# A change to a kernel

A Trainium2 kernel in raw Bass. Each change is traced through the code before it is run; then its result is given, and at the end why.

## The inputs

From the reference program:

~~~python
D_MODEL = 1024
BATCH = 1
SEQ = 1024
DEPTH = 1
SSD_HEADS = 8
SSD_HEAD_DIM = 64
SSD_INNER = SSD_HEADS * SSD_HEAD_DIM
SSD_GROUPS = 2
SSD_STATE = 128
SSD_CONV = 4
SSD_CHUNK = 128
SSD_XBC = SSD_INNER + 2 * SSD_GROUPS * SSD_STATE
DT_MIN = 0.001
DT_MAX = 0.1
MLA_HEADS = 8
MLA_NOPE = 64
MLA_ROPE = 32
MLA_QK = MLA_NOPE + MLA_ROPE
MLA_V = 64
MLA_Q_RANK = 256
MLA_KV_RANK = 128
MLA_INNER = MLA_HEADS * MLA_V
ROPE_THETA = 10000.0
ATTN_BLOCK = 128
MAX_POS_OFFSET = 4096
D_MIX = SSD_INNER + MLA_INNER
IN_SPLITS = (SSD_INNER, SSD_XBC, SSD_HEADS, MLA_Q_RANK, MLA_KV_RANK, MLA_ROPE)
D_IN_PROJ = sum(IN_SPLITS)
MOE_GROUPS = 4
MOE_EXPERTS_PER_GROUP = 8
MOE_EXPERTS = MOE_GROUPS * MOE_EXPERTS_PER_GROUP
MOE_TOP_K = 2
MOE_FF = 256
N_MOD = 6
EPS = 1e-6
kernel_name = "hymba_ssd_mla_hmoe_block"
~~~

The reference program's inputs, by name, type and shape:

~~~text
x: float32 [1, 1024, 1024]
c: float32 [1, 1024]
positions: int32 [1, 1024]
ada_w: float32 [1, 1024, 6144]
ada_b: float32 [1, 6144]
pre_norm_mix: float32 [1, 1024]
post_norm_mix: float32 [1, 1024]
pre_norm_ffn: float32 [1, 1024]
post_norm_ffn: float32 [1, 1024]
w_in: float32 [1, 1024, 1960]
conv_w: float32 [1, 4, 1024]
conv_b: float32 [1, 1024]
dt_bias: float32 [1, 8]
a_log: float32 [1, 8]
d_skip: float32 [1, 8]
ssd_norm: float32 [1, 512]
q_norm: float32 [1, 256]
w_uq: float32 [1, 256, 8, 96]
kv_norm: float32 [1, 128]
w_ukv: float32 [1, 128, 8, 128]
mla_out_norm: float32 [1, 512]
w_out: float32 [1, 1024, 1024]
w_group_router: float32 [1, 1024, 4]
b_group_router: float32 [1, 4]
w_expert_router: float32 [1, 1024, 32]
b_expert_router: float32 [1, 4, 8]
w_gate: float32 [1, 32, 1024, 256]
w_up: float32 [1, 32, 1024, 256]
w_down: float32 [1, 32, 256, 1024]
~~~

## The kernel

This version passes the check below. Parts that the changes do not touch are left out, as marked.

~~~python
import math
from contextlib import ExitStack
import numpy as np
import concourse.bass as bass
from concourse import mybir
F32 = mybir.dt.float32
BF16 = mybir.dt.bfloat16
I32 = mybir.dt.int32
ALU = mybir.AluOpType
ACT = mybir.ActivationFunctionType
AX_X = mybir.AxisListType.X
P = 128
# ... lines 13 to 18 left out
def hybrid_block(nc, x, c, positions, ada_w, ada_b, pre_norm_mix, post_norm_mix, pre_norm_ffn,
# ... lines 20 to 22 left out
    _, T, D = x.shape
    NT = T // P
# ... lines 25 to 38 left out
    HR = ROPE // 2
    QC = RQ // P
    REST = H + RQ + RKV + ROPE
    NG, EPG = b_expert_router.shape[1:]
    E = NG * EPG
# ... lines 44 to 46 left out
    HALF = 512
# ... lines 48 to 50 left out
    with ctx:
        def sem(name):
            return ctx.enter_context(nc.semaphore(name))
        at = [(nc.sbuf_base + 31) // 32 * 32]
# ... lines 55 to 60 left out
        ones = keep("ones", [P, P])
        tri = keep("tri", [P, P])
        tri_lt = keep("tri_lt", [P, P])
        iota_row = keep("iota_row", [P, P])
# ... lines 65 to 69 left out
        B2 = keep("B2", [P, D])
# ... lines 71 to 76 left out
        FRONT = at[0]
# ... lines 78 to 103 left out
        HT = P // 2
        RING = 6
        NTILE = (E + 2 * T // HT) // 2
        assert 2 * NTILE <= P
        idx_i = keep("idx_i", [P, NTILE], I32)
        dst_i = keep("dst_i", [P, NTILE], I32)
        v_tab = keep("v_tab", [P, 2, NT])
# ... lines 111 to 114 left out
        REGION = at[0]
        def place(name, off, shape, dt=F32):
            return nc.alloc_sbuf_tensor_at(name, shape, dt, offset=REGION + off)
        W_IN_B = KC * w_in.shape[2] * 4
        R_A = 0
# ... lines 120 to 122 left out
        R_U = R_Z + NT * IN_SSD * 4
        LAT = REST - H
        R_S = R_U + NT * LAT * 4
        R_END = R_S + 24576
# ... lines 127 to 143 left out
        junk = place("junk", R_END, [P, D])
# ... lines 145 to 181 left out
        cat_T = [place(f"cat_T{i}", o, [P, KC, P]) for i, o in enumerate((R_A + 90112, R_S))]
        h2 = [big(f"h2_{i}", R_U + 4096 * i) for i in range(2)]
        x2 = [big(f"x2_{i}", R_S + 4096 * (i + 1)) for i in range(2)]
        y_sc = big("y_sc", R_S + 12288)
        h2_rows = nc.dram_tensor("h2_rows", [T, D], F32).ap()
        y_rows = nc.dram_tensor("y_rows", [2 * T, D], F32).ap()
        x2_rows = nc.dram_tensor("x2_rows", [T, D], F32).ap()
        w_r = place("w_r", SLIM + 14 * 256, [P, KC, NG + E])
        fold = place("fold", R_U + 4096, [P, KC, P])
        fold_r = place("fold_r", R_U + 4096, [P, KC, NG + E])
        LANE = HT
        front = lambda name, off, shape: nc.alloc_sbuf_tensor_at(name, shape, F32, offset=FRONT + off)
        logits = front("logits", 0, [P, NT, NG + E])
# ... lines 195 to 201 stand in the diff
        rank, high, lane = (front(f"rank{i}", 3904 + 64 * i, [P, 2, NT]) for i in range(3))
# ... lines 203 to 210 stand in the diff
        picked = place("picked", R_S + 20480, [P, 2, NT, E])
# ... lines 212 to 221 stand in the diff
        assert len(W_OFF) == RING and all(o % 32 == 0 for o in W_OFF) and E * 4 == 128
        UNIT = 8
# ... lines 224 to 229 left out
        xg_T = [nc.alloc_sbuf_tensor_at(f"xg_T{i}", [P, KC, P], F32, offset=SPENT + 4096 * i) for i in range(2)]
        y_e = [place(f"y_e{i}", R_A + 24576 + 4096 * i, [P, D]) for i in range(2)]
        near_gu = place("near_gu", R_RT, [P, 2, KC * FF])
        near_dn = [nc.alloc_sbuf_tensor_at(f"near_dn{i}", [P, D], F32, offset=o) for i, o in enumerate((SPENT + 8192, FRONT))]
# ... lines 234 to 243 left out
        PS = ctx.enter_context(nc.psum_tensor("PS", [P, 8, HALF], F32))
        BANK = [PS[:, i, :] for i in range(8)]
        def on_pe(t):
            return sum(1 for v in PE_TILES if v < t)
        def pe_sum(t):
            n = PE_TILES.index(t) % 4 * 2
            return PS[:, n:n + 2, :].rearrange("p a n -> p (a n)")
        NAMES = """c_loaded small_loaded masks_made x_loaded0 x_loaded1 x_loaded2 x_loaded3 x_loaded4 x_loaded5 x_loaded6 x_loaded7
# ... lines 252 to 259 left out
            ssd_diag ssd_off ssd_state ssd_cbm ssd_arg ssd_xd ssd_xsk ssd_m ssd_y1 ssd_prev ssd_b ssd_exp
            ssd_xds ssd_prevd ssd_y ssd_offr fold_pool fold_pe fold_dve w_out_loaded ssd_ysum y_sq_done cat_done catT_done catT_act catT_dve yo_done
            yo_sq y_out x_res_loaded0 x_res_loaded1 x2_done x2_sq h2_half h2_done h2_stored0 h2_stored1 h2T_done
            h2T_act h2T_dve lg_done lg_read w_r_loaded rt_both w_loaded0 w_loaded1 w_loaded2 w_loaded3 w_loaded4 w_loaded5 pool_step dve_step""".split()
        S = {n: sem(n) for n in NAMES}
# ... lines 265 to 271 stand in the diff
            hT_dve unit_done unit_act unit_dve z_done z_read rest_done rest_read conv_done conv_silu consts_T
            consts_read kpe_step kpe_spread cn_done cT_done cT_read rope_step kn_done kn_act kn_dve qn_done qn_act qn_dve
            kpeT_done kpe_act kpe_dve kpe_copied pad_zeroed qpe_done qpeT_done qpe_act qpe_dve v_done v_read w_up_loaded trig_done c_sq_done angle_done""".split()
        S.update({new: S[old] for new, old in zip(LATE, EARLY, strict=False)})
        assert len(LATE) <= len(EARLY)
# ... lines 277 to 293 left out
        QUAD = NT // 2
# ... lines 295 to 309 left out
        def _(sp):
# ... lines 311 to 357 left out
            sp.dma_start(w_r[:, :, 0:NG], w_group_router[0].rearrange("(p k) n -> p k n", k=KC)).then_inc(S["w_r_loaded"], 16)
            sp.dma_start(w_r[:, :, NG:], w_expert_router[0].rearrange("(p k) n -> p k n", k=KC)).then_inc(S["w_r_loaded"], 16)
# ... lines 360 to 368 left out
        def _(pool):
            def link(ins):
                pool_steps[0] += 1
                ins.then_inc(S["pool_step"], 1)
                pool.wait_ge(S["pool_step"], pool_steps[0])
# ... lines 374 to 417 left out
            pool.tensor_tensor(f(dt_abs), f(dt_abs), f(dt_x), ALU.subtract).then_inc(S["dt_pos"], 1)
# ... lines 419 to 451 left out
        def _(act):
# ... lines 453 to 493 left out
            act.dma_start(rb_row[:, 0:NG], rows(b_group_router[0])).then_inc(S["small_loaded"], 16)
            act.dma_start(rb_row[:, NG:], rows(b_expert_router[0].rearrange("g e -> (g e)"))).then_inc(S["small_loaded"], 16)
# ... lines 496 to 583 left out
        def _(dve):
            step = step_dve
            def mark(ins):
                step[0] += 1
                ins.then_inc(S["dve_step"], 1)
                return step[0]
            def link(ins):
                dve.wait_ge(S["dve_step"], mark(ins))
# ... lines 592 to 599 left out
            def ada_chunk(n):
# ... lines 601 to 603 left out
                if k == 0:
                    if part > 1:
                        dve.wait_ge(S["mod_summed"], 4 * (part - 1))
                    ins = dve.tensor_scalar(acc[:, :], buf[:, :], c_act[:, 0:1], None, ALU.mult)
                else:
                    ins = dve.scalar_tensor_tensor(acc[:, :], buf[:, :], c_act[:, k:k + 1], acc[:, :],
                                                   ALU.mult, ALU.add)
                ins.then_inc(S["ada_step"], 1)
# ... lines 612 to 662 left out
            wide = [P, NT, HR]
# ... lines 664 to 678 left out
            def mod_rows(part):
                dve.wait_ge(S["rows_loaded"], 48)
                first, second = ((G1, B2), (A2, G2))[part - 1]
                for q in range(4):
# ... lines 683 to 685 left out
                    if part == 1 and q >= 2:
                        ins = dve.tensor_copy(o, b)
                    elif part == 2 and q < 2:
                        ins = dve.scalar_tensor_tensor(o, b, 1.0, o, ALU.add, ALU.mult)
                    else:
                        ins = dve.tensor_tensor(o, b, o, ALU.mult)
                    ins.then_inc(S["mod_rows_ready"], 1)
# ... lines 693 to 710 left out
            def conv(ct):
# ... lines 712 to 719 left out
                for j in range(PAD):
                    ins = dve.scalar_tensor_tensor(o, xbc[:, ct, j:j + T], w(j), o, ALU.mult, ALU.add)
                    if j < PAD - 1:
                        link(ins)
                ins.then_inc(S["conv_done"], 1)
# ... lines 725 to 743 left out
            def rotate(x1, x2, cs, sn, o1, o2, tmp, step, before):
# ... lines 745 to 747 left out
                dve.wait_ge(step, before + 4)
                dve.tensor_tensor(o1, tmp[0], tmp[1], ALU.subtract).then_inc(step, 1)
# ... lines 750 to 790 left out
            for st in range(UNITS + 5):
# ... lines 792 to 802 left out
                for q in range(GROUPS):
# ... lines 804 to 809 left out
                    if st == last_unit(q) + 5:
                        p, t0 = q // 2, (1 - q % 2) * QUAD
# ... lines 812 to 1055 left out
        def by_head(v, n):
            return v.unsqueeze(2).to_broadcast([P, v.shape[1], n])
# ... lines 1058 to 1062 left out
        def load_gate_up(eng, e, r):
            eng.dma_start(w_gu[r][:, 0, :, :], wg_v[e]).then_inc(S[f"w_loaded{r}"], 16)
            eng.dma_start(w_gu[r][:, 1, :, :], wu_v[e]).then_inc(S[f"w_loaded{r}"], 16)
        def load_down(eng, e, r):
            eng.dma_start(w_dn[r][:, :, :], wd_v[e]).then_inc(S[f"w_loaded{r}"], 16)
        def load_expert(eng, e, r):
            load_gate_up(eng, e, r)
# ... lines 1070 to 1075 stand in the diff
                                    bass.IndirectOffsetOnAxis(ap=idx_i[:, n:n + 1], axis=0),
                                    bounds_check=T - 1, oob_is_err=False).then_inc(S[f"xg_loaded{n % 2}"], 16)
        def steps(eng, run):
            eng.wait_ge(S["pairs_made"], 1)
            n_steps = eng.snap(eng.value_load(free_i[0:1, E - 1:E], min_val=1, max_val=NTILE))
            run(0, STEPS)
            with eng.If(n_steps > STEPS):
                run(STEPS, NTILE)
        def slot_of(eng, m):
            a = eng.value_load(pair_i[m:m + 1, 0:1], min_val=0, max_val=max(W_OFF) // (4 * UNIT))
# ... lines 1086 to 1091 stand in the diff
                def load_x(t):
                    if t >= 2:
                        sp.wait_ge(S["h2_half"], t - 1)
                        sp.wait_ge(S["h2T_done"], t - 1)
                        sp.wait_ge(S[f"x2_stored{t % 2}"], 16 * (t // 2))
                    sp.dma_start(x2[t % 2][:, :], x[0, t * P:(t + 1) * P, :]).then_inc(S[f"x_res_loaded{t % 2}"], 16)
                sp.dma_start(w_out_sb[:, :, :], w_out[0].rearrange("(p k) n -> p k n", k=KC)).then_inc(S["w_out_loaded"], 16)
# ... lines 1099 to 1104 stand in the diff
                    sp.dma_start(h2_rows[t * P:(t + 1) * P, :], h2[t % 2][:, :]).then_inc(S[f"h2_stored{t % 2}"], 16)
                    if t + 2 < NT:
                        load_x(t + 2)
                    if t == NT - 3:
                        sp.wait_ge(S["ssd_y"], NT)
                        load_expert(sp, 0, 0)
                        sp.wait_ge(S["cat_done"], NT)
                        load_expert(sp, 1, 1)
                        load_expert(sp, 2, 2)
                    if t == NT - 2:
# ... lines 1115 to 1126 stand in the diff
                def last_step(e):
# ... lines 1128 to 1133 stand in the diff
                    landed(e - 2)
                    used = last_step(e - RING)
# ... lines 1136 to 1138 left out
                    load_gate_up(sp, e, r)
                    sp.wait_ge(S["dn_done"], used)
                    load_down(sp, e, r)
                landed(E - 2)
                landed(E - 1)
                used = last_step(E - RING + 2)
# ... lines 1145 to 1156 left out
            def _(pool):
# ... lines 1158 to 1171 left out
                def gated_y(ch):
                    y = y_part[ch % 2][:, :]
                    pool.wait_ge(S["ssd_y1"], ch + 1)
                    pool.wait_ge(S["ssd_xsk"], ch + 1)
# ... lines 1176 to 1178 left out
                for t in range(-3, NT):
                    if tile(t):
                        inverse_root(pool, 5, t, S["yo_sq"], t + 1, 1, "rstd_yo")
# ... lines 1182 to 1184 left out
                        decayed(t + 3)
                    if tile(t + 2):
# ... lines 1187 to 1195 stand in the diff
                    pool.wait_ge(S[f"h2_stored{u}"], 16 * NT // 2)
                pool.wait_ge(S["idx_read"], 1)
                gather(pool, 0)
# ... lines 1199 to 1204 stand in the diff
                                            y_e[b][:, :], None,
                                            bounds_check=2 * T - 1, oob_is_err=False).then_inc(S[f"ye_stored{b}"], 16)
                def run(lo, hi):
                    for n in range(lo, hi):
# ... lines 1209 to 1211 left out
                        if n >= lo + 3:
                            scatter(n - 3)
                    for n in range(hi - 3, hi):
                        scatter(n)
                    for b in range(2):
                        pool.wait_ge(S[f"ye_stored{b}"], 16 * len(range(b, hi, 2)))
# ... lines 1218 to 1222 left out
            def _(pe):
# ... lines 1224 to 1226 left out
                pe.matmul(BANK[7][:, 0:NH], ones[:, :], adt_f, start=True, stop=True).then_inc(S["cums_done"], 1)
                pe.wait_ge(S["fold_pool"], 1)
                pe.matmul(BANK[5][:, 0:NG + E], ones[:, :], fold_r[:, 0, :], start=True, stop=True).then_inc(S["fold_pe"], 1)
                def busy(bank, n):
                    for _ in range(n):
                        pe.matmul(BANK[bank][:, 0:P], ident[:, :], ones[:, :], start=True, stop=True)
# ... lines 1233 to 1242 left out
                def turned(ch):
# ... lines 1244 to 1248 left out
                    if ch:
                        pe.wait_ge(S["ssd_b"], ch)
                        pe.wait_ge(S["ssd_cbm"], ch)
# ... lines 1252 to 1257 left out
                def states(ch):
# ... lines 1259 to 1265 left out
                    if ch < NT - 1:
                        pe.wait_ge(S["ssd_b"], ch + 1)
                        pe.wait_ge(S["ssd_xsk"], ch + 1)
# ... lines 1269 to 1296 left out
                def project(t, m0, m1):
                    for m in range(m0, m1):
                        j, k = m // KC, m % KC
# ... lines 1300 to 1310 stand in the diff
                def h2_T_of(t):
                    pe.wait_ge(S["x2_done"], t + 1)
# ... lines 1313 to 1319 left out
                def route(t):
                    pe.wait_ge(S["h2T_act"], t + 1)
                    pe.wait_ge(S["h2T_dve"], t + 1)
                    for k in range(KC):
                        last = pe.matmul(BANK[4][:, 0:NG + E], h2_T[:, k, :], w_r[:, k, :], start=(k == 0), stop=(k == KC - 1))
                    last.then_inc(S["lg_done"], 1)
                for t in range(-3, NT):
# ... lines 1327 to 1364 left out
                    if 0 <= t < NT - 2:
                        h2_T_of(t)
# ... lines 1367 to 1394 stand in the diff
                    for k in range(KC // 2) if lower else range(KC // 2, KC):
                        last = pe.transpose(BANK[k // 4][:, k % 4 * P:(k % 4 + 1) * P], x_g[n % 2][:, k::KC], ident[:, :])
# ... lines 1397 to 1399 left out
                def gate_up(n, w):
# ... lines 1401 to 1409 left out
                    for s_ in range(2):
# ... lines 1411 to 1417 left out
                        last.then_inc(S["gu_done" if s_ else "gate_done"], 1)
# ... lines 1419 to 1470 left out
            def _(act):
# ... lines 1472 to 1475 left out
                def b_of(ch):
# ... lines 1477 to 1479 left out
                    act.activation(b_tok[ch % 2][:, :], BANK[1][:, 0:G * P], ACT.Copy).then_inc(S["ssd_b"], 1)
# ... lines 1481 to 1484 left out
                def y_squares(t):
# ... lines 1486 to 1489 left out
                    act.activation(junk[:, 0:INNER], y_mla[:, t, :], ACT.Square, scale=INNER ** -0.5,
# ... lines 1491 to 1493 left out
                    act.activation(junk[:, 0:IN_SSD], zs[:, t, :], ACT.Square, scale=IN_SSD ** -0.5,
                                   accum_out=stat[:, 3, t:t + 1]).then_inc(S["y_sq_done"], 1)
                def cat_half(t):
                    act.wait_ge(S["catT_done"], t + 1)
                    if t >= 2:
                        act.wait_ge(S["yo_done"], t - 1)
                    for k in range(KC // 2):
                        last = act.activation(cat_T[t % 2][:, k, :], BANK[4][:, k * P:(k + 1) * P], ACT.Copy, scale=cat_gain[:, k:k + 1])
                    last.then_inc(S["catT_act"], 1)
                def out_square(t):
                    act.wait_ge(S["yo_done"], t + 1)
# ... lines 1505 to 1511 stand in the diff
                    act.wait_ge(S["yo_sq"], t + 1)
                    act.wait_ge(S["y_sq_done"], min(2 * (t + 3), 2 * NT))
                    act.activation(junk[:, :], x2[t % 2][:, :], ACT.Square, scale=D ** -0.5,
                                   accum_out=stat[:, 6, t:t + 1]).then_inc(S["x2_sq"], 1)
                def h2T_half(t):
                    act.wait_ge(S["h2T_done"], t + 1)
                    if t:
                        act.wait_ge(S["lg_done"], t)
                    act.activation(h2_T[:, 0:KC // 2, :], BANK[4].rearrange("p (k n) -> p k n", n=P), ACT.Copy)\
                        .then_inc(S["h2T_act"], 1)
# ... lines 1522 to 1541 left out
                act.wait_ge(S["route_act"], 1)
                act.activation(g_ex[:, :, :], g_ex[:, :, :], ACT.Exp).then_inc(S["router_exp"], 1)
                act.wait_ge(S["route_act"], 2)
                act.activation(e2[:, :], e2[:, :], ACT.Exp).then_inc(S["router_exp"], 1)
# ... lines 1546 to 1552 left out
                def silu(n):
                    b = n % 2
                    act.wait_ge(S["gate_done"], n + 1)
# ... lines 1556 to 1612 left out
            def _(dve):
                def link(ins):
                    step_dve[0] += 1
                    ins.then_inc(S["dve_step"], 1)
                    dve.wait_ge(S["dve_step"], step_dve[0])
# ... lines 1618 to 1623 left out
                dve.tensor_tensor(flat(dec_out), flat(tot), flat(acs), ALU.subtract).then_inc(S["cums_read"], 1)
                dve.wait_ge(S["fold_pe"], 1)
                dve.tensor_tensor(rb_row[:, :], BANK[5][:, 0:NG + E], rb_row[:, :], ALU.add).then_inc(S["fold_dve"], 1)
# ... lines 1627 to 1633 left out
                def xsk_of(ch):
                    if ch >= 2:
                        dve.wait_ge(S["ssd_ysum"], ch - 1)
                    dve.tensor_tensor(heads(xsk[ch % 2][:, :]), heads(BANK[0]), by_head(dsk[:, :], HD), ALU.mult)\
                        .then_inc(S["ssd_xsk"], 1)
                def cb_of(ch):
                    dve.wait_ge(S["ssd_b"], ch + 1)
                    dve.tensor_tensor(cb[ch % 2][:, :, :], BANK[1][:, G * P:2 * G * P].rearrange("p (g l) -> p g l", g=G),
                                      tri[:, :].unsqueeze(1).to_broadcast([P, G, P]), ALU.mult).then_inc(S["ssd_cbm"], 1)
# ... lines 1643 to 1648 left out
                def masked(ch, g):
                    if g == 0:
                        dve.wait_ge(S["ssd_cbm"], ch + 1)
# ... lines 1652 to 1663 left out
                def state_of(ch):
                    dve.wait_ge(S["ssd_state"], ch + 1)
                    if ch:
                        dve.wait_ge(S["ssd_prevd"], ch)
                        dve.wait_ge(S["ssd_off"], ch)
                        ins = dve.tensor_tensor(state[:, :], BANK[0], state_d[:, :], ALU.add)
                    else:
                        ins = dve.tensor_copy(state[:, :], BANK[0])
                    ins.then_inc(S["ssd_prev"], 1)
                def y_diag(ch):
                    y = y_part[ch % 2][:, :]
                    dve.wait_ge(S["ssd_diag"], ch + 1)
                    if ch:
                        dve.wait_ge(S["ssd_offr"], ch)
                        ins = dve.tensor_tensor(y, BANK[3], y, ALU.add)
                    else:
                        ins = dve.tensor_copy(y, BANK[3])
                    ins.then_inc(S["ssd_y1"], 1)
                def joined(t):
                    dve.wait_ge(S["rstd_y"], t + 1)
# ... lines 1684 to 1688 left out
                def cat_half(t):
                    dve.wait_ge(S["catT_done"], t + 1)
                    if t >= 2:
                        dve.wait_ge(S["yo_done"], t - 1)
                    dve.tensor_tensor(cat_T[t % 2][:, KC // 2:, :], BANK[5].rearrange("p (k n) -> p k n", n=P),
                                      cat_gain[:, KC // 2:].unsqueeze(2).to_broadcast([P, KC // 2, P]), ALU.mult)\
# ... lines 1695 to 1701 stand in the diff
                    dve.wait_ge(S["y_out"], t + 1)
                    dve.wait_ge(S[f"x_res_loaded{t % 2}"], 16 * (t // 2 + 1))
                    dve.tensor_tensor(x2[t % 2][:, :], y_sc[:, :], x2[t % 2][:, :], ALU.add).then_inc(S["x2_done"], 1)
                def h2_of(t):
                    dve.wait_ge(S["rstd_x2"], t + 1)
                    if t >= 2:
# ... lines 1708 to 1716 stand in the diff
                        dve.wait_ge(S["lg_done"], t)
                    dve.tensor_copy(h2_T[:, KC // 2:, :], BANK[5].rearrange("p (k n) -> p k n", n=P))\
                        .then_inc(S["h2T_dve"], 1)
                def logits_of(t):
                    dve.wait_ge(S["lg_done"], t + 1)
                    dve.wait_ge(S["rstd_x2"], t + 1)
                    dve.scalar_tensor_tensor(logits[:, t, :], BANK[4][:, 0:NG + E], rstd[:, 6, t:t + 1], rb_row[:, :], ALU.mult, ALU.add)\
                        .then_inc(S["lg_read"], 1)
                def choose(t):
                    dve.wait_ge(S["lg_read"], t + 1)
                    lg = logits[:, t, 0:NG]
                    link(dve.tensor_reduce(g_max[:, t:t + 1], lg, AX_X, ALU.max))
                    link(dve.scalar_tensor_tensor(g_code[:, :], lg, g_max[:, t:t + 1], rev[:, 0:NG], ALU.is_equal, ALU.mult))
# ... lines 1730 to 1733 left out
                    link(dve.max(top8[:, t, :], lm[:, :]))
                    link(dve.max_index(at8[:, :], top8[:, t, :], lm[:, :]))
                    link(dve.tensor_copy(cand[:, 0:2], at8[:, 0:2]))
                    for j in range(2):
                        ins = dve.tensor_scalar(picked[:, j, t, :], iota_row[:, 0:E], cand[:, j:j + 1], None, ALU.is_equal)
                    link(ins)
                    ins = dve.tensor_tensor(both[:, t, :], picked[:, 0, t, :], picked[:, 1, t, :], ALU.add)
                    if t < NT - 1:
                        link(ins)
                        ins = dve.tensor_tensor(before[:, t + 1, :], before[:, t, :], both[:, t, :], ALU.add)
                    ins.then_inc(S["rt_both"], 1)
                def own_rank(t0, t1, b):
                    n = t1 - t0
                    rk = BANK[b][:, 0:n * E].rearrange("p (t e) -> p t e", e=E)
                    for j in range(2):
# ... lines 1749 to 1770 stand in the diff
                        y_diag(t + 2)
                    if tile(t + 3):
                        xd_of(t + 3)
                    if t == -1:
# ... lines 1775 to 1786 stand in the diff
                        arg_of(t + 3, 0)
                        cb_of(t + 3)
# ... lines 1789 to 1796 stand in the diff
                    if tile(t + 2) and t >= -1:
                        cat_half(t + 2)
# ... lines 1799 to 1806 left out
                    if t == -1:
                        dve.memset(before[:, 0, :], 0.0)
                        for j in range(2):
                            dve.tensor_scalar(v_tab[:, j, :], tok_id[:, :], 2.0, float(1 + j), ALU.mult, ALU.add)
                        dve.tensor_scalar(rev[:, :], iota_row[:, 0:E], -1.0, 64.0, ALU.mult, ALU.add).then_inc(S["rev_made"], 1)
                    if 1 <= t < NT - 1:
# ... lines 1813 to 1855 stand in the diff
                link(ins)
                link(dve.tensor_scalar(upto, incl, tok_id[:, 0:1], None, ALU.is_le))
                link(dve.tensor_reduce(he_f, upto, AX_X, ALU.add))
                link(dve.tensor_scalar(he_f, he_f, float(E - 1), None, ALU.min))
                link(dve.scalar_tensor_tensor(off_hit, iota_row[:, 0:E], he_f, off_row, ALU.is_equal, ALU.mult))
                link(dve.tensor_reduce(off_f, off_hit, AX_X, ALU.add))
# ... lines 1862 to 1865 left out
                dve.wait_ge(S["h2_done"], NT)
                dve.tensor_scalar(free_i[:, :], free_i[:, :], 1, None, ALU.logical_shift_right).then_inc(S["pairs_made"], 1)
                dve.wait_ge(S["router_exp"], 2)
                link(dve.tensor_reduce(g_sum[:, :], g_ex[:, :, :], AX_X, ALU.add))
                link(dve.scalar_tensor_tensor(den[:, :], e2[:, :], 1.0, g_sum[:, :], ALU.add, ALU.mult))
# ... lines 1871 to 1966 left out
~~~

## The check

Each version is built for the chip and then run in the instruction-level simulator with its race detector on. The run must end, and the outputs must be finite and agree with the reference within bounds. A version can fail by a data race, a semaphore race, a deadlock, NaN or inf, wrong values, a read of memory that it has not written, or a refusal by the build. The simulator fills memory that was never written with NaN and refuses most reads of bytes that still belong to an earlier tile.

## Change 1, to the kernel above

~~~diff
--- before.py
+++ after.py
@@ -195,7 +195,7 @@
         both = front("both", 1152, [P, NT, E])
         before = front("before", 2176, [P, NT, E])
         lm, cand = (front(f"lm{i}", 3200 + 128 * i, [P, E]) for i in range(2))
-        g_max, m1, m2 = (front(f"top{i}", 3584 + 32 * i, [P, NT]) for i in range(3))
+        g_max = front("top0", 3584, [P, NT])
         code = front("code", 3680, [P, 1])
         g_code, g_mask = (front(f"g_code{i}", 3712 + 32 * i, [P, NG]) for i in range(2))
         rev = front("rev", 3776, [P, E])
@@ -203,8 +203,7 @@
         g_ex = front("g_ex", 4096, [P, NT, NG])
         g_sum, e2, den = (front(f"den{i}", 4224 + 32 * i, [P, NT]) for i in range(3))
         top8 = front("top8", 4320, [P, NT, 8])
-        at8 = nc.alloc_sbuf_tensor_at("at8", [P, 8], mybir.dt.uint32, offset=FRONT + 4320 + 256)
-        print(at[0], FRONT, REGION)
+        at8 = nc.alloc_sbuf_tensor_at("at8", [P, 8], mybir.dt.uint32, offset=FRONT + 4576)
         R_RT = R_A + 161792
         R_XG = R_RT + 16384
         lane_oh = place("lane_oh", R_S + 16384, [P, 2, NT, LANE])
@@ -212,10 +211,13 @@
         prod = place("prod", R_S + 22528, [P, 2, NT, E])
         half_oh = place("half_oh", R_S + 12288, [P, 2, NT, 2 * NTILE])
         late = lambda name, i, shape: place(name, R_S + 4096 + 128 * i, shape)
-        n_half, base_t, zero32, incl, upto, off_row, off_hit = (late(f"late{i}", i, [P, E])[:, :] for i in range(7))
+        n_half, base_t, near32, incl, upto, off_row, off_hit = (late(f"late{i}", i, [P, E])[:, :] for i in range(7))
         he_f, off_f = (late(f"he{i}", 7 + i, [P, 1])[:, :] for i in range(2))
         base_j, half_j = (late(f"base_j{i}", 9 + i, [P, 2, NT]) for i in range(2))
-        put_f = place("put_f", R_S + 4096 + 128 * 11, [P, 2, NTILE])
+        put_f = place("put_f", R_S + 4096 + 128 * 11, [P, NTILE])
+        put_i = place("put_i", R_S + 4096 + 128 * 11, [P, NTILE], I32)
+        SLOT_PARTS = ((0, 0, NT), (1, 0, NT // 2), (1, NT // 2, NT))
+        assert 4 * T <= 2 ** 23 and T & (T - 1) == 0
         HID_BANK = (4, 7)
         assert FF == FC * P and FC == len(HID_BANK)
         W_OFF = [R_A + 32768, R_A + 57344, R_A + 112640, R_A + 88064, R_A, R_A + 137216]
@@ -265,7 +267,7 @@
         LATE = """tx_done tx_act tx_dve gu_done silu_done hid_done th_done th_read dn_done ye_act ye_dve ye_stored0
             ye_stored1 w_ready w_here tx_half x2_stored0 x2_stored1 x2_back near_gu_act near_gu_dve near_dn_act near_dn_dve pair_step pairs_made xg_loaded0 xg_loaded1 ya_scaled ysum_done ysum_sq o_scaled o_done o_stored yg_loaded0 yg_loaded1 yg_loaded2
             yg_loaded3 yg_loaded4 yg_loaded5 yg_loaded6 yg_loaded7 moe_stored w_diag ysum_pe
-            rstd_y rstd_yo rstd_x2 rank_early rev_made gate_done router_exp route_act ranks_done slots_done idx_done idx_read""".split()
+            rstd_y rstd_yo rstd_x2 rank_early rev_made gate_done router_exp route_act ranks_done slots_done idx_done idx_read dst_read""".split()
         EARLY = """x_loaded0 x_loaded1 win_x_loaded0 win_rest_loaded ada_loaded0 ada_loaded1 first_loaded2 ada_row_loaded
             first_loaded0 first_loaded1 first_loaded3 first_loaded4 first_loaded5 first_loaded6 first_loaded7 first_copied first_turned
             c_ready ada_step acc_ready mod1_ready mod_rows_ready mod_summed sq_done xn_done xT_done hT_act
@@ -1070,6 +1072,7 @@
             load_down(eng, e, r)
         EB = NG
         ROUND = float(2 ** 23)
+        FAR = 1.5 * ROUND
         STEPS = 23
         def gather(pool, n):
             pool.indirect_dma_start(x_g[n % 2][:, :], None, h2_rows,
@@ -1086,6 +1089,8 @@
             return ring[:, bass.ds(a, SLOT), :].rearrange("p a b -> p (a b)")
         def tile(t):
             return 0 <= t < NT
+        def out_bank(t):
+            return 0 if t == NT - 1 else 6
         with nc.Block() as block:
             @block.sync
             def _(sp):
@@ -1099,6 +1104,9 @@
                 load_x(0)
                 load_x(1)
                 for t in range(NT):
+                    if t == NT - 1:
+                        sp.wait_ge(S["yo_done"], NT)
+                        load_gate_up(sp, 4, 4)
                     sp.wait_ge(S["x2_done"], t + 1)
                     sp.dma_start(x2_rows[t * P:(t + 1) * P, :], x2[t % 2][:, :]).then_inc(S[f"x2_stored{t % 2}"], 16)
                     sp.wait_ge(S["h2_done"], t + 1)
@@ -1115,12 +1123,7 @@
                         sp.wait_ge(S["catT_done"], NT)
                         sp.wait_ge(S["yo_done"], NT - 1)
                         load_expert(sp, 3, 3)
-                sp.wait_ge(S["yo_done"], NT)
-                load_expert(sp, 4, 4)
-                sp.wait_ge(S["lg_done"], NT)
-                sp.wait_ge(S["h2_stored0"], 16 * NT // 2)
-                sp.wait_ge(S["h2_stored1"], 16 * NT // 2)
-                load_expert(sp, 5, 5)
+                load_down(sp, 4, 4)
                 def landed(e):
                     sp.wait_ge(S[f"w_loaded{e % RING}"], 3 * 16 * (e // RING + 1))
                     sp.sem_inc(S["w_ready"], 1)
@@ -1128,6 +1131,10 @@
                     return sp.value_load(free_i[0:1, e:e + 1], min_val=1, max_val=NTILE)
                 for e in range(RING - 2):
                     landed(e)
+                sp.wait_ge(S["lg_done"], NT)
+                sp.wait_ge(S["xg_loaded0"], 16)
+                sp.wait_ge(S["xg_loaded1"], 16)
+                load_expert(sp, 5, 5)
                 sp.wait_ge(S["pairs_made"], 1)
                 for e in range(RING, E):
                     r = e % RING
@@ -1187,9 +1194,6 @@
                         inverse_root(pool, 3, t + 2, S["y_sq_done"], 2 * (t + 3), 2, "rstd_y")
                     if tile(t):
                         inverse_root(pool, 6, t, S["x2_sq"], t + 1, 1, "rstd_x2")
-                    if t == NT - 1:
-                        pool.wait_ge(S["h2_half"], NT)
-                        pool.tensor_tensor(h2[t % 2][:, :], h2[t % 2][:, :], B2[:, :], ALU.add).then_inc(S["h2_done"], 1)
                     if 0 < t + 3 < NT - 1:
                         carried(t + 3)
                 for u in range(2):
@@ -1199,6 +1203,8 @@
                 gather(pool, 1)
                 def scatter(n):
                     b = n % 2
+                    if n == 0:
+                        pool.wait_ge(S["dst_read"], 1)
                     pool.wait_ge(S["ye_act"], n + 1)
                     pool.wait_ge(S["ye_dve"], n + 1)
                     pool.indirect_dma_start(y_rows, bass.IndirectOffsetOnAxis(ap=dst_i[:, n:n + 1], axis=0),
@@ -1300,11 +1306,15 @@
                         if m == 0:
                             pe.wait_ge(S["catT_act"], t + 1)
                             pe.wait_ge(S["catT_dve"], t + 1)
-                            if t:
+                            if t == NT - 1:
+                                pe.wait_ge(S["ssd_xsk"], NT)
+                                pe.wait_ge(S["ssd_b"], NT)
+                                pe.wait_ge(S["ssd_cbm"], NT)
+                            elif t:
                                 pe.wait_ge(S["y_out"], t)
                             else:
                                 pe.wait_ge(S["cums_read"], 2)
-                        last = pe.matmul(BANK[6 + j], cat_T[t % 2][:, k, :],
+                        last = pe.matmul(BANK[out_bank(t) + j], cat_T[t % 2][:, k, :],
                                          w_out_sb[:, k, j * HALF:(j + 1) * HALF], start=(k == 0), stop=(k == KC - 1))
                         if m == 2 * KC - 1:
                             last.then_inc(S["yo_done"], 1)
@@ -1367,28 +1377,29 @@
                     if tile(t + 1):
                         project(t + 1, 14, 16)
                 pe.wait_ge(S["rt_both"], NT - 1)
-                pe.matmul(BANK[1][:, 0:(NT - 1) * E], tri_lt[:, :], both[:, 0:NT - 1, :].rearrange("p t e -> p (t e)"), start=True, stop=False)
-                pe.matmul(BANK[1][:, 0:(NT - 1) * E], ones[:, :], before[:, 0:NT - 1, :].rearrange("p t e -> p (t e)"), start=False, stop=True)\
+                pe.matmul(BANK[2][:, 0:(NT - 1) * E], tri_lt[:, :], both[:, 0:NT - 1, :].rearrange("p t e -> p (t e)"), start=True, stop=False)
+                pe.matmul(BANK[2][:, 0:(NT - 1) * E], ones[:, :], before[:, 0:NT - 1, :].rearrange("p t e -> p (t e)"), start=False, stop=True)\
                     .then_inc(S["rank_early"], 1)
-                busy(2, 20)
+                pe.wait_ge(S["y_out"], NT - 1)
+                busy(7, 18)
                 h2_T_of(NT - 1)
-                busy(2, 4)
+                busy(7, 4)
                 route(NT - 1)
-                busy(2, 21)
+                busy(7, 16)
                 pe.wait_ge(S["rt_both"], NT)
                 pe.matmul(BANK[2][:, 0:E], ones[:, :], before[:, NT - 1, :], start=True, stop=False)
                 pe.matmul(BANK[2][:, 0:E], ones[:, :], both[:, NT - 1, :], start=False, stop=True)
                 pe.matmul(BANK[3][:, 0:E], tri_lt[:, :], both[:, NT - 1, :], start=True, stop=False)
                 pe.matmul(BANK[3][:, 0:E], ones[:, :], before[:, NT - 1, :], start=False, stop=True).then_inc(S["ranks_done"], 1)
                 busy(5, 24)
-                for j in range(2):
-                    pe.wait_ge(S["slots_done"], j + 1)
-                    for t in range(NT):
+                for i, (j, t0, t1) in enumerate(SLOT_PARTS):
+                    pe.wait_ge(S["slots_done"], i + 1)
+                    for t in range(t0, t1):
                         for u in range(2):
                             last = pe.matmul(BANK[6][u * LANE:(u + 1) * LANE, 0:NTILE], lane_oh[:, j, t, :], half_oh[:, j, t, u::2],
                                              start=(j == 0 and t == 0), stop=(j == 1 and t == NT - 1))
                 last.then_inc(S["idx_done"], 1)
-                busy(5, 36)
+                busy(5, 26)
                 def tokens_T(n, lower):
                     if lower:
                         pe.wait_ge(S[f"xg_loaded{n % 2}"], 16 * (n // 2 + 1))
@@ -1505,7 +1516,7 @@
                     act.wait_ge(S["y_sq_done"], min(2 * (t + 2), 2 * NT))
                     if t:
                         act.wait_ge(S["x2_sq"], t)
-                    act.activation(junk[:, :], PS[:, 6:8, :].rearrange("p a n -> p (a n)"),
+                    act.activation(junk[:, :], PS[:, out_bank(t):out_bank(t) + 2, :].rearrange("p a n -> p (a n)"),
                                    ACT.Square, scale=D ** -0.5, accum_out=stat[:, 5, t:t + 1]).then_inc(S["yo_sq"], 1)
                 def x2_square(t):
                     act.wait_ge(S["x2_done"], t + 1)
@@ -1695,7 +1706,7 @@
                         .then_inc(S["catT_dve"], 1)
                 def scaled_out(t):
                     dve.wait_ge(S["rstd_yo"], t + 1)
-                    yb = PS[:, 6:8, :].rearrange("p a n -> p (a n)")
+                    yb = PS[:, out_bank(t):out_bank(t) + 2, :].rearrange("p a n -> p (a n)")
                     dve.scalar_tensor_tensor(y_sc[:, :], yb, rstd[:, 5, t:t + 1], G1[:, :], ALU.mult, ALU.mult)\
                         .then_inc(S["y_out"], 1)
                 def x2_of(t):
@@ -1708,9 +1719,9 @@
                         dve.wait_ge(S[f"h2_stored{t % 2}"], 16 * (t // 2))
                     dve.scalar_tensor_tensor(h2[t % 2][:, :], x2[t % 2][:, :], rstd[:, 6, t:t + 1], A2[:, :], ALU.mult, ALU.mult)\
                         .then_inc(S["h2_half"], 1)
-                    if t < NT - 1:
-                        dve.wait_ge(S["h2_half"], t + 1)
-                        dve.tensor_tensor(h2[t % 2][:, :], h2[t % 2][:, :], B2[:, :], ALU.add).then_inc(S["h2_done"], 1)
+                def shifted(t):
+                    dve.wait_ge(S["h2_half"], t + 1)
+                    dve.tensor_tensor(h2[t % 2][:, :], h2[t % 2][:, :], B2[:, :], ALU.add).then_inc(S["h2_done"], 1)
                 def h2T_half(t):
                     dve.wait_ge(S["h2T_done"], t + 1)
                     if t:
@@ -1749,22 +1760,21 @@
                         ins = dve.tensor_tensor(prod[:, j, t0:t1, :], picked[:, j, t0:t1, :], rk, ALU.mult)
                     link(ins)
                     link(dve.tensor_reduce(rank[:, :, t0:t1], prod[:, :, t0:t1, :], AX_X, ALU.add))
+                def own_lane(t0, t1):
                     r, hi, lo = (v[:, :, t0:t1] for v in (rank, high, lane))
-                    link(dve.tensor_scalar(hi, r, 1.0 / HT, 0.4921875, ALU.mult, ALU.subtract))
-                    link(dve.tensor_scalar(hi, hi, 1.5 * ROUND, None, ALU.add))
-                    link(dve.tensor_scalar(lo, hi, 1.5 * ROUND, -float(HT), ALU.subtract, ALU.mult))
-                    link(dve.tensor_tensor(lo, lo, r, ALU.add))
-                def lanes(t0, t1):
-                    n = t1 - t0
+                    link(dve.tensor_scalar(hi, r, HT / 2 - 0.5, FAR * HT, ALU.subtract, ALU.add))
+                    link(dve.scalar_tensor_tensor(lo, hi, FAR * HT, r, ALU.subtract, ALU.subtract, reverse1=True))
+                EARLY_T = NT - 1
+                def lanes(j):
+                    link(dve.tensor_tensor(lane_oh[:, j, 0:EARLY_T, :], iota_row[:, 0:LANE].unsqueeze(1).to_broadcast([P, EARLY_T, LANE]),
+                                           lane[:, j, 0:EARLY_T].unsqueeze(2).to_broadcast([P, EARLY_T, LANE]), ALU.is_equal))
+                def lane_values(j):
+                    link(dve.tensor_tensor(lane_oh[:, j, 0:EARLY_T, :], lane_oh[:, j, 0:EARLY_T, :],
+                                           v_tab[:, j, 0:EARLY_T].unsqueeze(2).to_broadcast([P, EARLY_T, LANE]), ALU.mult))
+                def last_lanes(t):
                     for j in range(2):
-                        ins = dve.tensor_tensor(lane_oh[:, j, t0:t1, :], iota_row[:, 0:LANE].unsqueeze(1).to_broadcast([P, n, LANE]),
-                                                lane[:, j, t0:t1].unsqueeze(2).to_broadcast([P, n, LANE]), ALU.is_equal)
-                    link(ins)
-                def lane_values(t0, t1):
-                    n = t1 - t0
-                    for j in range(2):
-                        ins = dve.tensor_tensor(lane_oh[:, j, t0:t1, :], lane_oh[:, j, t0:t1, :],
-                                                v_tab[:, j, t0:t1].unsqueeze(2).to_broadcast([P, n, LANE]), ALU.mult)
+                        ins = dve.tensor_scalar(lane_oh[:, j, t, :], iota_row[:, 0:LANE], lane[:, j, t:t + 1], v_tab[:, j, t:t + 1],
+                                                ALU.is_equal, ALU.mult)
                     link(ins)
                 for t in range(-3, NT):
                     if tile(t + 2):
@@ -1775,12 +1785,15 @@
                         cat_half(0)
                     if t == NT - 1:
                         dve.wait_ge(S["rank_early"], 1)
-                        own_rank(0, NT - 1, 1)
+                        own_rank(0, NT - 1, 2)
                     if tile(t):
                         scaled_out(t)
                         x2_of(t)
                     if t == NT - 1:
-                        lanes(0, NT - 1)
+                        own_lane(0, NT - 1)
+                        lanes(0)
+                        h2T_half(t)
+                        lanes(1)
                     if 1 <= t < NT - 1:
                         logits_of(t - 1)
                     if tile(t + 3):
@@ -1789,8 +1802,11 @@
                         xsk_of(t + 3)
                     if tile(t + 2) and t >= -1:
                         joined(t + 2)
+                    if t == NT - 2:
+                        h2T_half(t)
                     if 0 <= t < NT - 1:
                         h2_of(t)
+                        shifted(t)
                     if tile(t + 3):
                         arg_of(t + 3, 1)
                         masked(t + 3, 0)
@@ -1813,43 +1829,43 @@
                         if t == 1:
                             dve.wait_ge(S["rev_made"], 1)
                         choose(t - 1)
-                    if tile(t):
+                    if 0 <= t < NT - 2:
                         h2T_half(t)
                     if t == NT - 2:
                         logits_of(t)
                         choose(t)
                 h2_of(NT - 1)
+                lane_values(0)
                 logits_of(NT - 1)
                 choose(NT - 1)
                 wide = lambda v, n: v[:, :].unsqueeze(2).to_broadcast([P, NT, n])
-                dve.tensor_tensor(g_ex[:, :, :], logits[:, :, 0:NG], wide(g_max, NG), ALU.subtract).then_inc(S["route_act"], 1)
-                dve.tensor_tensor(e2[:, :], top8[:, :, 1], top8[:, :, 0], ALU.subtract).then_inc(S["route_act"], 1)
-                lane_values(0, NT - 1)
+                shifted(NT - 1)
+                lane_values(1)
                 dve.wait_ge(S["x2_stored0"], 16 * NT // 2)
-                dve.memset(zero32, 0.0)
+                dve.memset(near32, -FAR)
                 dve.wait_ge(S["ranks_done"], 1)
                 link(dve.tensor_scalar(n_half, BANK[2][:, 0:E], 1.0, 1.0 / HT, ALU.max, ALU.mult))
-                link(dve.tensor_scalar(n_half, n_half, 0.49, ROUND, ALU.add, ALU.add))
-                link(dve.tensor_scalar(n_half, n_half, -ROUND, None, ALU.add))
-                link(dve.tensor_tensor_scan(incl, n_half, zero32, 0.0, ALU.add, ALU.add))
+                link(dve.tensor_scalar(n_half, n_half, 0.49, FAR, ALU.add, ALU.add))
+                link(dve.tensor_tensor_scan(incl, n_half, near32, 0.0, ALU.add, ALU.add))
                 link(dve.tensor_tensor(base_t, incl, n_half, ALU.subtract))
                 own_rank(NT - 1, NT, 3)
-                lanes(NT - 1, NT)
-                lane_values(NT - 1, NT)
+                own_lane(NT - 1, NT)
+                last_lanes(NT - 1)
                 flat2 = lambda v: v[:, :, :].rearrange("p j t -> p (j t)")
                 link(dve.tensor_tensor(prod[:, :, :, :].rearrange("p j t e -> p (j t) e"), picked[:, :, :, :].rearrange("p j t e -> p (j t) e"),
                                        base_t.unsqueeze(1).to_broadcast([P, 2 * NT, E]), ALU.mult))
                 link(dve.tensor_reduce(flat2(base_j), prod[:, :, :, :].rearrange("p j t e -> p (j t) e"), AX_X, ALU.add))
-                link(dve.scalar_tensor_tensor(flat2(half_j), flat2(high), -1.5 * ROUND, flat2(base_j), ALU.add, ALU.add))
-                for j in range(2):
-                    dve.tensor_tensor(half_oh[:, j, :, :], iota_row[:, 0:2 * NTILE].unsqueeze(1).to_broadcast([P, NT, 2 * NTILE]),
-                                      half_j[:, j, :].unsqueeze(2).to_broadcast([P, NT, 2 * NTILE]), ALU.is_equal)\
+                link(dve.scalar_tensor_tensor(flat2(half_j), flat2(high), 1.0 / HT, flat2(base_j), ALU.mult, ALU.add))
+                for j, t0, t1 in SLOT_PARTS:
+                    dve.tensor_tensor(half_oh[:, j, t0:t1, :], iota_row[:, 0:2 * NTILE].unsqueeze(1).to_broadcast([P, t1 - t0, 2 * NTILE]),
+                                      half_j[:, j, t0:t1].unsqueeze(2).to_broadcast([P, t1 - t0, 2 * NTILE]), ALU.is_equal)\
                         .then_inc(S["slots_done"], 1)
                 dve.wait_ge(S["idx_done"], 1)
-                link(dve.tensor_scalar(put_f[:, 0, :], BANK[6][:, 0:NTILE], 0.0, float(2 * T + 1), ALU.is_equal, ALU.mult))
-                link(dve.scalar_tensor_tensor(put_f[:, 1, :], BANK[6][:, 0:NTILE], -1.0, put_f[:, 0, :], ALU.add, ALU.add))
-                link(dve.tensor_copy(dst_i[:, :], put_f[:, 1, :]))
-                dve.tensor_scalar(idx_i[:, :], dst_i[:, :], 1, None, ALU.logical_shift_right).then_inc(S["idx_read"], 1)
+                link(dve.tensor_scalar(put_f[:, :], BANK[6][:, 0:NTILE], ROUND - 1.0, None, ALU.add))
+                dve.tensor_scalar(idx_i[:, :], put_i[:, :], 1, 2 * T - 1, ALU.logical_shift_right, ALU.bitwise_and).then_inc(S["idx_read"], 1)
+                dve.tensor_scalar(dst_i[:, :], put_i[:, :], 4 * T - 1, None, ALU.bitwise_and).then_inc(S["dst_read"], 1)
+                dve.tensor_tensor(g_ex[:, :, :], logits[:, :, 0:NG], wide(g_max, NG), ALU.subtract).then_inc(S["route_act"], 1)
+                dve.tensor_tensor(e2[:, :], top8[:, :, 1], top8[:, :, 0], ALU.subtract).then_inc(S["route_act"], 1)
                 dve.tensor_scalar(free_i[:, :], incl, 1.0, None, ALU.add).then_inc(S["pair_step"], 1)
                 for i, o in enumerate(W_OFF):
                     ins = dve.memset(off_row[:, i::RING], float(o // (4 * UNIT)))
~~~

### Trace

1. The diff, in order.
 - Front names: `m1`, `m2` go, `g_max` keeps offset 3584, `at8` keeps 4320 + 256 = 4576, and a print goes.
 - Late area: `zero32` becomes `near32`; `put_f` becomes `[P, NTILE]` with int alias `put_i`; `SLOT_PARTS` is new.
 - Semaphores and constants: `dst_read`, `FAR`, `out_bank` (tile 7 in banks 0/1, others in 6/7).
 - SP: expert 4 is split into gate/up before the last x2 store and down after the loop. Expert 5 now follows four `landed` calls and waits on `lg_done` and both `xg_loaded`.
 - Pool: the last B2 add goes; `scatter(0)` waits `dst_read`.
 - PE: the last `project` waits change, early ranks move to bank 2, busy work moves to bank 7, and the slot matmuls run in three parts.
 - ACT/DVE: output reads use `out_bank`. `shifted`, `own_lane`, `lanes(j)`, `lane_values(j)` and `last_lanes` are new, and `h2T_half` moves earlier for tiles 6 and 7.
 - Tail: scan, half index and slot decoding are rewritten; `g_ex` and `e2` move after the index.

2. Sizes. T=1024, NT=8, E=32, HT=64, so NTILE = (32 + 2048/64)/2 = 32. `put_f` takes 128 bytes at R_S+5504, inside the x2[0] area R_S+4096..8192. `dve.wait_ge(S["x2_stored0"], 16 * NT // 2)`, which is 64, precedes the first late write. Both views have 4-byte elements and one address. The link after `put_f` orders the reads through `put_i`. Whether an unseen line still names `m1` or `m2` cannot be read; no printed line does.

3. Semaphore count. LATE rows hold 12, 24, 8 and 13 names: 57. EARLY rows hold 8, 9, 10, 11, 13 and 15: 66. The assert holds, and `dst_read` shares the 57th early name, `qpe_done`. The reset between the phases is in left-out lines, so a stale value cannot be tested there.

4. Is the lane arithmetic exact? FAR*HT = 1.5·2^29, where fp32 spacing is 64. `r - 31.5` is exact. For r=0 and r=63 the offsets are -31.5 and +31.5, both rounding to 0; r=64 gives 32.5, rounding to 64. No tie arises for integer r. So `high` = FAR·64 + 64h. The next line takes high − FAR·64 = 64h, and reversed subtract gives r − 64h, in 0..63. Whether the builder takes `reverse1` on this call is not visible in the printed code.

5. Scan. FAR = 12582912 has spacing 1. Count 1 gives 0.5056, rounding to 1; 64 gives 1.49, to 1; 65 gives 1.5056, to 2. So `n_half` = FAR + k. The scan adds the running state, then −FAR: a plain cumulative integer. FAR plus at most 64 stays below 2^24. `base_t` = previous sum − FAR, exact. The reduce over a one-hot row keeps it. `half_j` = high/64 + base_j = (FAR+h) + (prev−FAR) = prev+h. All four users agree. Lines 1862 to 1865 are left out; every printed later consumer uses `incl`, which keeps its meaning.

6. Decoding. Bank 6 holds v = 0 when empty, else 2·tok+1+j, 1..2048. Adding 2^23−1: v=0 gives 0x4AFFFFFE. `& 4095` is 4094 > 2047, so it is skipped; `>>1 & 2047` is 2047 > 1023, skipped. v≥1 gives 0x4B000000 + (v−1). Masked, dst = 2·tok+j and idx = tok. v=2048 gives dst 2047, idx 1023. The ops are bitwise, and the Trainium skill's page on DVE scalar operands states that raw-bit mode passes immediates and lanes unconverted. Correct.

7. lane_oh coverage. `lanes(0)`, `lanes(1)` and both `lane_values` cover tiles 0..6; `last_lanes(7)` does compare and multiply in one instruction with two fp32 `[P,1]` scalars, a legal pair. `own_lane(0,7)` follows the linked reduce of `own_rank`, and `own_lane(7,8)` the second. `high` is whole before `half_j`.

8. Slot matmuls. Parts (0,0..7), (1,0..3), (1,4..7) wait for 1, 2, 3. DVE increments in exactly that order, each with its range. Start occurs at (0,0) and stop at (1,7). The two u groups lie on partitions 0..63 and 64..127, different quadrants, so one start does not clear the other.

9. Banks 0/1 for tile 7. Can SSD data still be read there? Bank 0 readers: `xd_of`, `xsk_of`, `state_of`. Bank 1 readers: ACT `b_of` and DVE `cb_of`. The new waits need `ssd_xsk`, `ssd_b` and `ssd_cbm` at 8. The last state is ch 6, read from bank 0; chunk 7's x heads are afterwards read from that same bank by `xsk_of(7)`, so xsk 8 stands behind it provided the unseen `turned` guards the overwrite. The x heads come at DVE t=4, well before `catT_dve` 8 at t=5, so no cycle. Next writer of banks 0/1 is `tokens_T(0)`, behind xg_loaded, idx_read, and hence `scaled_out(7)`, itself behind ACT's `yo_sq`. Closed.

10. Bank 2. Early ranks are written after `rt_both` 7, at the point where `busy(2, 20)` already wrote bank 2, so no SSD reader is newly exposed. DVE reads it in `own_rank(0, NT - 1, 2)`. The next PE write waits `rt_both` 8, raised by `choose(7)`, later on DVE. Busy no longer touches bank 2 between them.

11. Bank 7. `busy(7, 18)` waits `y_out` 7, so `scaled_out(6)` has read banks 6/7, and ACT's square came before it through `rstd_yo`. Tile 7's output is in 0/1. Slot matmuls in bank 6 also follow. No collision.

12. Moved `h2T_half`. At DVE t=6 it waits `h2T_done` 7 and `lg_done` 6. The PE transpose waits `x2_done` 7, raised by `x2_of(6)` earlier in the iteration; `logits_of(5)` is also earlier. Nothing printed makes that transpose need h2_of(6). At t=7: `rank_early` needs `rt_both` 7 from `choose(6)` at t=6. Then x2_of(7) releases `h2_T_of(7)`, after which `h2T_half(7)` passes. Lines 1327 to 1364 are left out, so the PE side of tile 6 is only partly shown.

13. B2 add. `shifted` runs for 0..6 in the loop and 7 after it: eight `h2_done` increments, all from DVE, each after `h2_half` t+1. SP's store waits t+1. Pool's removed block loses only its own h2_half wait. Totals match `wait_ge(S["h2_done"], NT)`.

14. SP. At t=7 `yo_done` 8 depends on project(7), not on the x2 store behind it. Expert 4 keeps the same area and guard as before, and reaches 48 on `w_loaded4` before the loop's `landed(4)`. Expert 5 drops the h2_stored waits, but the gathers that raise xg_loaded are behind Pool's h2_stored waits. Those gathers need idx_read, which needs only already issued SP work (x2 stores and h2 stores). No cycle; `landed(5)` comes after its load.

15. Pool. `idx_read` follows the idx write; `dst_read` follows the dst write. Only n=0 waits, and later scatters issue after it on the same queue. DVE goes from the idx write to the dst write without needing Pool.

16. Late `g_ex`. `near_dn[1]` lies at FRONT over `logits` (0..1152) and `g_max`. Could it be overwritten first? Its ready semaphore is `near_dn_dve`. DVE's copies would come after `g_ex`, behind the waits of the `link` calls that follow it, and ACT passes `route_act` 1 and 2 before `silu`. `router_exp` is waited on later than `route_act` is raised, so ACT and DVE do not block each other.

17. Weighing: the arithmetic, index decoding, bank moves and reordered waits all close. The riskiest access is project(7) into banks 0/1, closed by the waits on `ssd_xsk`, `ssd_b` and `ssd_cbm` at NT. Remaining doubt lies in left-out lines and the `reverse1` argument. The forecast is a pass.

Verdict before the run: it passes the check (chance of passing: 83 in 100).

### Result

The version read memory that it had not written, or went out of bounds.

~~~text
RuntimeError: Attempt to read data for sbuf tensor put_i_259 (id: 216) accessed memory that's potentially conflicting with
  - put_f_258 (line 117, 
~~~

## Trying a fix

The message refuses a read of `put_i_259` (id 216): its bytes potentially conflict with `put_f_258`, whose entry is cut after "line 117,". The change places two tensors at `R_S + 4096 + 128 * 11`. After `idx_done`, DVE writes `put_f`; the `idx_i` instruction then reads `put_i`, which nothing has written. Equal address and element size do not make them one tensor, and `link` supplies order, not ownership. The repair needs one tensor both written and read. Dropping `put_f` and writing `put_i` directly suffices, as `free_i` already takes an fp32 sum. The converted integer is 2^23−1+v: empty slots give 4095 and 2047, beyond both bounds, while v≥1 gives v−1 and (v−1)>>1. The same masks therefore serve. No other printed pair added by the change writes one name and reads another.

~~~diff
--- before.py
+++ after.py
@@ -215,5 +215,4 @@
         he_f, off_f = (late(f"he{i}", 7 + i, [P, 1])[:, :] for i in range(2))
         base_j, half_j = (late(f"base_j{i}", 9 + i, [P, 2, NT]) for i in range(2))
-        put_f = place("put_f", R_S + 4096 + 128 * 11, [P, NTILE])
         put_i = place("put_i", R_S + 4096 + 128 * 11, [P, NTILE], I32)
         SLOT_PARTS = ((0, 0, NT), (1, 0, NT // 2), (1, NT // 2, NT))
@@ -1862,5 +1861,5 @@
                         .then_inc(S["slots_done"], 1)
                 dve.wait_ge(S["idx_done"], 1)
-                link(dve.tensor_scalar(put_f[:, :], BANK[6][:, 0:NTILE], ROUND - 1.0, None, ALU.add))
+                link(dve.tensor_scalar(put_i[:, :], BANK[6][:, 0:NTILE], ROUND - 1.0, None, ALU.add))
                 dve.tensor_scalar(idx_i[:, :], put_i[:, :], 1, 2 * T - 1, ALU.logical_shift_right, ALU.bitwise_and).then_inc(S["idx_read"], 1)
                 dve.tensor_scalar(dst_i[:, :], put_i[:, :], 4 * T - 1, None, ALU.bitwise_and).then_inc(S["dst_read"], 1)
~~~

The linked instruction now writes every element of the tensor that both decoding instructions read, so the refusal should vanish. The sums lie below 2^24, so conversion to int32 is exact, and empty slots still decode past 2047 and 1023. No wait, count or space total grows. The remaining risk is a fault the stop hid: the late `g_ex` and `e2`, expert 5's moved load, or code in left-out lines. A pass is likely. Chance of passing: 82 in 100.

The patched version passed the check.

The run confirms that one tensor, written and read as `put_i`, passes; it was not run on a chip. The patch cures the refusal and adds no order. It gives up the change's raw-bit reading of fp32: the sum is now converted to int32, so an empty slot masks to 4095 instead of 4094, both out of bounds. The dtype of `free_i`, which the try took as its precedent, stands in left-out lines; that `put_i` is int32 is printed. The single write and both masks stay, and the printed code shows no other place to mend.

## Why change 1 failed

The deciding rule comes from the check's statement: most reads of bytes that still belong to an earlier tile are refused. The bytes belong to the tensor under which they were last written; that the tensor read has the same address, and that the read is ordered after the write, does not change this. Before the change, each tensor in the decoding was read under the name it was written by, and `dve.tensor_copy` carried the value from `put_f` to `dst_i`.

On a chip the write is ordered before the read by the `dve_step` wait, and the raw-bit read is what the arithmetic intends, so only the checker objects (the failing version was not run there).

The trace in hindsight. Step 2 went wrong. It says "Both views have 4-byte elements and one address. The link after `put_f` orders the reads through `put_i`." It checked size, address and order, and took two `place` allocations for two views of one tensor. It did not ask who writes those bytes under the name `put_i`. The printed code answers: `place` returns `nc.alloc_sbuf_tensor_at(name, shape, dt, offset=REGION + off)`, a new tensor at each call.

Step 6 rests on the same read and tested only its arithmetic, which holds. Step 17 then named the bank 0/1 write as the riskiest access, though `put_i` was a new name read without a write. Its doubt about `reverse1` was no fault: the patched version keeps that line and passes.

To carry over. When a change reinterprets bits through a second raw allocation over the same bytes, look for the last write to them before the read; if it was made under the other name, this simulator refuses most such reads however well they are ordered, whereas one tensor both written and read is accepted.
